# A change to a kernel

A Trainium2 kernel in raw Bass. Each change is traced through the code before it is run; then its result is given, and at the end why.

## The inputs

From the reference program:

~~~python
D_MODEL = 1024
BATCH = 1
SEQ = 256
DEPTH = 1
D_FF = 2816
A_HEADS = 8
A_HEAD_DIM = 64
A_WIDTH = A_HEADS * A_HEAD_DIM
MOBA_BLOCK = 256
MOBA_TOPK = 3
Q_CHUNK = 64
G_GROUPS = 8
G_CHUNK = 128
G_WIDTH = 512
G_GROUP_DIM = G_WIDTH // G_GROUPS
IN_WIDTH = 3 * A_WIDTH + 2 * G_WIDTH
N_BRANCHES = 2
EPS = 1e-6
N_META = 16
NORM_EPS = 1e-6
HG_HEADS = 8
HG_DK = D_MODEL // HG_HEADS
HG_DV = D_MODEL // HG_HEADS
HG_WIDTH = HG_HEADS * HG_DK
HG_CHUNK = 16
MLA_HEADS = 8
QK_NOPE = 128
QK_ROPE = 64
V_HEAD = 128
Q_LORA = 256
KV_LORA = 256
ROPE_THETA = 10000.0
ATTN_BLOCK = 128
FFN_HIDDEN = ((8 * D_MODEL + 3 * 256 - 1) // (3 * 256)) * 256
IN_SIZES = (HG_WIDTH, HG_WIDTH, HG_WIDTH, HG_WIDTH,
            Q_LORA, KV_LORA, QK_ROPE,
            D_MODEL, D_MODEL)
IN_COLS = sum(IN_SIZES)
_drawn_inputs = setup_inputs
def setup_inputs(seed=0):
    out = dict(first_inputs(seed))
    for name, value in second_inputs(seed + 1).items():
        if name != "x":
            out[name + "_2"] = value
    return out
def setup_inputs(seed=0):
    import zlib
    import numpy as np
    out = dict(_drawn_inputs(seed))
    spreads = {}
    factors = {'gmlp_ln_g': 6.617,
     'gmlp_ln_b': 8.0,
     'b_gate': 8.0,
     'b_gate_2': 8.0,
     'lb_logits_2': 16.969,
     'hg_norm_g_2': 26.184,
     'q_a_norm_g_2': 8.0,
     'kv_a_norm_g_2': 8.0,
     'mix_post_g_2': 3.463,
     'ffn_pre_g_2': 3.474,
     'ffn_post_g_2': 16.215}
    for name, (base, spread) in spreads.items():
        noise = np.random.default_rng([zlib.crc32(name.encode()), seed]).standard_normal(out[name].shape)
        drawn = base * np.exp(spread * noise) if base else spread * noise
        out[name] = __import__('jax').numpy.asarray(drawn.astype(out[name].dtype))
    for name, factor in factors.items():
        out[name] = (out[name] * factor).astype(out[name].dtype)
    return out
~~~

## The kernel

This version passes the check below. Parts that the changes do not touch are left out, as marked.

~~~python
from contextlib import ExitStack
import numpy as np
import concourse.bass as bass
from concourse import mybir
F32 = mybir.dt.float32
F32R = mybir.dt.float32r
ALU = mybir.AluOpType
ACT = mybir.ActivationFunctionType
AX_X = mybir.AxisListType.X
P = 128
D = 1024
DC = D // P
SEQ = 256
META = 16
L2 = SEQ + META
X_ROW = 320
WARM_UP = 8
X0 = META
FF = 2816
PAIRS = FF // 256
NT = SEQ // P
# ... lines 22 to 39 left out
VEC_ROWS = [("ffn1_norm", 8), ("mix_norm", 8), ("ffn2_norm", 8), ("final_norm", 8), ("mix_pre_g_2", 8),
            ("mix_post_g_2", 8), ("ffn_pre_g_2", 8), ("ffn_post_g_2", 8), ("b_gate", 16), ("b_gate_2", 16),
            ("lb_logits_2", 16), ("hg_norm_g_2", 1), ("q_a_norm_g_2", 2), ("kv_a_norm_g_2", 2)]
VEC = {}
_at = 0
for _name, _k in VEC_ROWS:
    VEC[_name] = _at
    _at += _k
NVEC = _at
# ... lines 49 to 52 left out
def constants():
# ... lines 54 to 63 left out
    for i, h in enumerate(LEVELS):
# ... lines 65 to 68 left out
SEMS = """
slab_used hi_ready lo_ready slab0_in hi0_ready lo0_ready hi1_ready lo1_ready slab1_in
x_loaded0 x_loaded1 vec_loaded id_loaded tab_loaded ws_loaded gm_loaded meta_loaded store_done
# ... lines 72 to 78 stand in the diff
gelu_done gsig_done s1_mm s1_masked s1_biased exp1_done p1_ready p1_T p1_copied pv1_mm attn_hi attn_lo
ln_stats vln_ready mixed_mm gm_ready gm_hi gm_lo merged1 merged1b half21 half_done m_hi m_lo
""".split()
# ... lines 82 to 86 left out
gsigb_done gsiga_done merged2 m2_hi m2_lo mg_done msq_done out_first mg_scaled spread h_first
""".split()
def program(nc, a, vec_d, id_d, tab_d, out):
    ctx = ExitStack()
    with ctx:
# ... lines 92 to 97 left out
        ps = ctx.enter_context(nc.psum_tensor("ps", [P, 8, 512], F32))
# ... lines 99 to 105 left out
        a_hi = sb("a_hi", [P, DC, SEQ], F32R)
        a_lo = sb("a_lo", [P, DC, SEQ], F32R)
        h = sb("h", [P, DC, SEQ], F32)
        sq = sb("sq", [P, DC, SEQ], F32)
        ar = sb("ar", [P, 17408], F32)
        tab = sb("tab", [P, TAB], F32)
        ident = sb("ident", [P, P], F32)
        vec = sb("vec", [P, NVEC], F32)
        gfp = sb("gfp", [P, DC], F32)
        fg2 = sb("fg2", [P, DC], F32)
        lb = sb("lb", [P, 6, DC], F32)
# ... lines 117 to 120 left out
        ss = sb("ss", [P, 2, L2], F32)
# ... lines 122 to 139 left out
        x_tok = view(0, NT, D)
# ... lines 141 to 226 left out
        def mixer1_act(act, split_hi, input_hi):
# ... lines 228 to 244 left out
            for i in range(26):
# ... lines 246 to 258 left out
                if i == 5:
                    act.wait_ge(s["lb_ready"], 1)
                    nc.scalar.activation(lb[:, 1:3, :], lb[:, 1:3, :], ACT.Exp).then_inc(s["lb_exp"], 1)
# ... lines 262 to 280 left out
                if i == 15:
                    act.wait_ge(s["gm_ready"], 1)
                    nc.scalar.activation(a_hi[:, 4:8, :], tA.rearrange("p (c t) -> p c t", c=4), ACT.Copy).then_inc(s["gm_hi"], 1)
                if i == 17:
                    for c in range(16):
                        act.wait_ge(s["evac"], 10 + c // 2 + 1)
                        nc.scalar.activation(gates[:, c, :], gates[:, c, :], ACT.Sigmoid,
                                             bias=vec[:, VEC["b_gate"] + c:VEC["b_gate"] + c + 1]).then_inc(s["gsig_done"], 1)
        def mixer1_dve(dve, split_lo, seq, input_lo, residual, inverse):
# ... lines 290 to 300 left out
            def spatial_weights_and_meta():
# ... lines 302 to 312 left out
                nc.vector.tensor_tensor(x_lo[:, :, SEQ:L2], meta[:, 0], x_hi[:, :, SEQ:L2].bitcast(F32),
                                        ALU.subtract).then_inc(s["meta_lo"], 1)
            def group_scores(g):
# ... lines 316 to 320 left out
                for b in range(2):
                    nc.vector.scalar_tensor_tensor(out=S1[:, 2 * b:2 * b + 2, 0:P],
                                                   in0=ps[:, 6 + b, 0:SEQ].rearrange("p (h k) -> p h k", h=2),
                                                   scalar=AD ** -0.5, in1=m0, op0=ALU.mult, op1=ALU.add).then_inc(s["s1_masked"], 1)
                nc.vector.scalar_tensor_tensor(out=S1[:, :, P:], in0=ps[:, 4:6, :].rearrange("p b (h k) -> p (b h) k", h=2),
                                               scalar=AD ** -0.5, in1=m1, op0=ALU.mult, op1=ALU.add).then_inc(s["s1_masked"], 1)
# ... lines 327 to 337 left out
            def attn_lo(g):
                dve.wait_ge(s["attn_hi"], g + 1)
                nc.vector.tensor_tensor(a_lo[:, 2 * g:2 * g + 2, :].rearrange("p c t -> p (c t)"), ps[:, 4, :],
                                        a_hi[:, 2 * g:2 * g + 2, :].rearrange("p c t -> p (c t)").bitcast(F32),
                                        ALU.subtract).then_inc(s["attn_lo"], 1)
# ... lines 343 to 348 left out
            def layer_norm_apply():
# ... lines 350 to 352 left out
                for t in range(NT):
                    nc.vector.tensor_scalar(vg[:, t, :], vg[:, t, :], small[:, 48 + 4 * t:49 + 4 * t], small[:, 60 + t:61 + t],
                                            ALU.subtract, ALU.mult).then_inc(s["vln_ready"], 1)
            def merged_lo(k, c0, c1):
                src = tA if c0 == 0 else tC[:, SEQ * (c0 - 4):SEQ * (c1 - 4)]
                dve.wait_ge(s["m_hi"], k + 1)
                nc.vector.tensor_tensor(x_lo[:, c0:c1, 0:SEQ], src.rearrange("p (c t) -> p c t", t=SEQ), x_hi[:, c0:c1, 0:SEQ].bitcast(F32),
                                        ALU.subtract).then_inc(s["m_lo"], 1)
# ... lines 361 to 372 left out
            for i in range(26):
# ... lines 374 to 388 left out
                elif i < 22:
# ... lines 390 to 395 left out
                    if i == 19:
                        dve.wait_ge(s["evac"], 20)
                        nc.vector.tensor_tensor(tA, tA, tB, ALU.add).then_inc(s["merged1"], 1)
# ... lines 399 to 401 left out
                    if i == 21:
                        dve.wait_ge(s["evac"], 21)
                        for half in range(2):
# ... lines 405 to 415 left out
                            nc.vector.tensor_tensor(tC[:, v], tC[:, v], tD[:, v], ALU.add).then_inc(s["merged1b"], 1)
# ... lines 417 to 447 left out
                if i == 15:
                    spatial_gate()
                    dve.wait_ge(s["gm_hi"], 1)
                    nc.vector.tensor_tensor(a_lo[:, 4:8, :], tA.rearrange("p (c t) -> p c t", c=4),
                                            a_hi[:, 4:8, :].bitcast(F32), ALU.subtract).then_inc(s["gm_lo"], 1)
        def mixer2_act(act, split_hi, load_table):
# ... lines 454 to 465 left out
            for src, _, dst, g in latent:
                for c in range(2):
                    k = VEC[g] + c
                    nc.scalar.activation(dst[:, c, :], src[:, c, :], ACT.Copy, scale=vec[:, k:k + 1]).then_inc(s["ac_hi"], 1)
            for i in range(2, 43):
# ... lines 471 to 474 left out
                if i >= 39:
                    j = i - 39
                    if j == 3:
                        load_table(ACT.Sqrt)
                        for c in range(2):
# ... lines 480 to 483 left out
                            nc.scalar.activation(sq[:, 6 + c, :], mixer2_out(j)[:, c, :], ACT.Square).then_inc(s["msq_done"], 1)
                            k = VEC["mix_post_g_2"] + 6 + c
                            nc.scalar.activation(mg[:, 6 + c, :], mixer2_out(j)[:, c, :], ACT.Copy,
                                                 scale=vec[:, k:k + 1]).then_inc(s["mg_done"], 1)
                        continue
                    act.wait_ge(s["slab_used"], n + i + 1)
                    nc.scalar.activation(sq[:, 2 * j:2 * j + 2, :], mixer2_out(j), ACT.Square).then_inc(s["msq_done"], 1)
                    for c in range(2):
                        k = VEC["mix_post_g_2"] + 2 * j + c
                        nc.scalar.activation(mg[:, 2 * j + c, :], mixer2_out(j)[:, c, :], ACT.Copy,
                                             scale=vec[:, k:k + 1]).then_inc(s["mg_done"], 1)
# ... lines 495 to 577 left out
                if i == 31:
                    for b in range(2):
                        act.wait_ge(s["o_final"], b + 1)
                        nc.scalar.activation(a_hi[:, 4 * b:4 * b + 4, :], q2[:, 4 * b:4 * b + 4, :], ACT.Copy).then_inc(s["o_hi"], 1)
# ... lines 582 to 585 left out
        def mixer2_dve(dve, split_lo, seq, inverse, input_lo):
# ... lines 587 to 600 left out
            def pair_scores(p):
# ... lines 602 to 607 left out
                for t, (v, src, m, _) in enumerate(parts):
                    nc.vector.scalar_tensor_tensor(out=v, in0=src, scalar=MLA_SCALE, in1=m, op0=ALU.mult, op1=ALU.add).then_inc(s["s2_masked"], 1)
# ... lines 610 to 625 left out
            def forget(j):
# ... lines 627 to 629 left out
                nc.vector.tensor_scalar(k2[:, 2 * j:2 * j + 2, :], f2[:, 2 * j:2 * j + 2, :], -1.0, 1.0, ALU.mult,
                                        ALU.add).then_inc(s["f_ready"], 1)
            def level(l):
                size = LEVELS[l]
                dve.wait_ge(s["lvl_mm"], l + 1)
                if size == 0:
                    nc.vector.tensor_tensor(q2, q2, f2[:, :, X0:], ALU.mult).then_inc(s["hg_ready"], 1)
# ... lines 637 to 675 left out
            for j, (dst, w, _, _, _, _, _) in enumerate(latent):
# ... lines 677 to 679 left out
                nc.vector.tensor_tensor(dst[:, :, w - SEQ:], acc(j, SEQ), bc(R2[:, X0:], 2), ALU.mult).then_inc(s["evac"], 1)
            for j, (_, _, sqs, _, _, _, o) in enumerate(latent):
                dve.wait_ge(s["csq_done"], j + 1)
                nc.vector.tensor_tensor(o, sqs[:, 0, :], sqs[:, 1, :], ALU.add).then_inc(s["css_ready"], 1)
            split_lo(n + 4)
            dve.wait_ge(s["evac"], E2 + 2)
            for j, (src, _, _, hi, lo, g, _) in enumerate(latent):
                for c in range(2):
                    dve.wait_ge(s["ac_hi"], 2 * j + c + 1)
                    k = VEC[g] + c
                    nc.vector.scalar_tensor_tensor(out=lo[:, c, :], in0=src[:, c, :], scalar=vec[:, k:k + 1],
                                                   in1=hi[:, c, :].bitcast(F32), op0=ALU.mult, op1=ALU.subtract).then_inc(s["ac_lo"], 1)
            for i in range(2, 43):
                if i < 39 and i not in (7, 8):
                    dve.wait_ge(s["slab_used"], n + i + 1)
                if i == 2:
                    nc.vector.tensor_tensor(k_pe[:, 0:META], ps[:, 7, SEQ:L2], R2[:, 0:META], ALU.mult)
                    nc.vector.tensor_tensor(k_pe[:, X0:], ps[:, 7, 0:SEQ], R2[:, X0:], ALU.mult).then_inc(s["evac"], 1)
# ... lines 698 to 724 left out
                elif 15 <= i < 19:
                    j = i - 15
                    nc.vector.tensor_tensor(gB[:, 2 * j:2 * j + 2, :], acc(i, SEQ), bc(R2[:, X0:], 2), ALU.mult).then_inc(s["evac"], 1)
# ... lines 728 to 734 left out
                elif 27 <= i < 31:
# ... lines 736 to 738 left out
                    nc.vector.tensor_tensor(hgs[:, 2 * j:2 * j + 2, :], acc(i, SEQ), bc(R2[:, X0:], 2), ALU.mult).then_inc(s["evac"], 1)
                elif 31 <= i < 35:
                    j = i - 31
                    nc.vector.tensor_tensor(gA[:, 2 * j:2 * j + 2, :], acc(i, SEQ), bc(R2[:, X0:], 2), ALU.mult).then_inc(s["evac"], 1)
                elif 35 <= i < 39:
# ... lines 744 to 750 left out
                    nc.vector.tensor_tensor(m, m, yb[:, 2 * j:2 * j + 2, :], ALU.add).then_inc(s["merged2"], 1)
                    dve.wait_ge(s["merged2"], j + 1)
                    dve.wait_ge(s["m2_hi"], j + 1)
                    nc.vector.tensor_tensor(x_lo[:, 2 * j:2 * j + 2, 0:SEQ], m, x_hi[:, 2 * j:2 * j + 2, 0:SEQ].bitcast(F32),
                                            ALU.subtract).then_inc(s["m2_lo"], 1)
                if i == 4:
                    for k, (dst, src) in enumerate(((r_q, r_q), (r_kv, r_kv), (rcol[:, 1, 2:5], rcol[:, 0, 2:5]))):
# ... lines 758 to 788 left out
                if i == 31:
                    dve.wait_ge(s["obc_mm"], 1)
                    dve.wait_ge(s["silu2_done"], 8)
                    k = VEC["hg_norm_g_2"]
                    for b in range(2):
                        o = q2[:, 4 * b:4 * b + 4, :]
                        seq(nc.vector.tensor_tensor(o, o, ps[:, 4 + 2 * b:6 + 2 * b, :].rearrange("p b (h t) -> p (b h) t", h=2), ALU.mult))
                        nc.vector.scalar_tensor_tensor(out=o, in0=o, scalar=vec[:, k:k + 1], in1=hgs[:, 4 * b:4 * b + 4, :],
                                                       op0=ALU.mult, op1=ALU.mult).then_inc(s["o_final"], 1)
                if i == 31:
                    for b in range(2):
# ... lines 800 to 805 stand in the diff
            dve.wait_ge(s["mg_done"], 8)
            dve.wait_ge(s["x2_done"], 2 * DC)
            for b in range(4):
                v, hb = mg[:, 2 * b:2 * b + 2, :], h[:, 2 * b:2 * b + 2, :]
                if b == 0:
                    for c in range(2):
                        nc.vector.tensor_tensor(mg[:, c, :], mg[:, c, :], r, ALU.mult).then_inc(s["mg_scaled"], 1)
                        dve.wait_ge(s["mg_scaled"], c + 1)
                        nc.vector.tensor_tensor(h[:, c, :], h[:, c, :], mg[:, c, :], ALU.add).then_inc(s[("h_first", "h_new")[c]], 1)
                    input_lo(0, g, 32, (a_hi, a_lo), chunks=(0,))
                    continue
# ... lines 817 to 826 stand in the diff
        @block.sync
        def _(sp):
            xs = a["x"][0].rearrange("(i p) d -> p i d", p=P)
            w0 = a["ffn1_w_gate"][0].rearrange("(k p) c -> p k c", p=P)[:, :, 0:256]
            for half in range(2):
                c, k = slice(512 * half, 512 * half + 512), slice(4 * half, 4 * half + 4)
                sp.dma_start(x_tok[:, :, c], xs[:, :, c]).then_inc(s[f"x_loaded{half}"], 16)
# ... lines 834 to 902 left out
            for i in range(NT):
                for b in range(2):
                    c = slice(512 * b, 512 * b + 512)
                    sp.wait_ge(s["out_copied"], 2 * i + b + 1)
                    sp.dma_start(out[0, P * i:P * (i + 1), c], out_tok[:, i, c]).then_inc(s["store_done"], 16)
            sp.wait_ge(s["store_done"], 2 * 16 * NT)
        @block.gpsimd
        def _(pool):
            chain = [0]
            def seq(ins):
                chain[0] += 1
                ins.then_inc(s["pool_chain"], 1)
                pool.wait_ge(s["pool_chain"], chain[0])
            def sum_squares(dst, src, done, base, chunks=DC):
                pool.wait_ge(s[done], base + 1)
                seq(nc.gpsimd.tensor_tensor(dst, src[:, 0, :], src[:, 1, :], ALU.add))
                for c in range(2, chunks):
                    if c % 2 == 0:
                        pool.wait_ge(s[done], base + c // 2 + 1)
                    last = nc.gpsimd.tensor_tensor(dst, dst, src[:, c, :], ALU.add)
                    if c < chunks - 1:
                        seq(last)
                last.then_inc(s["ss_ready"], 1)
            ssx = ss[:, 0, X0:]
# ... lines 927 to 930 left out
            nc.gpsimd.memset(ones[:], 1.0 / D).then_inc(s["ones_ready"], 1)
# ... lines 932 to 946 left out
            seq(nc.gpsimd.tensor_tensor(vg, vg, ln_g.unsqueeze(1).to_broadcast([P, NT, GW]), ALU.mult))
            nc.gpsimd.tensor_tensor(vg, vg, ln_b.unsqueeze(1).to_broadcast([P, NT, GW]), ALU.add).then_inc(s["vln_ready"], 1)
            pool.wait_ge(s["mean_done"], 2)
            sum_squares(ssx, sq, "sq_done", 8)
            pool.wait_ge(s["mean_done"], 3)
            sum_squares(ssx, sq, "sq_done", 12)
            pool.wait_ge(s["tab_loaded"], 16)
            pool.wait_ge(s["ss_ready"], 4)
            cos_x = tab[:, T_COS + X0:T_COS + L2].unsqueeze(1).to_broadcast([P, 2, SEQ])
            sin_x = tab[:, T_SIN + X0:T_SIN + L2].unsqueeze(1).to_broadcast([P, 2, SEQ])
            for part, (v, sw, cos, sin) in enumerate(((k_pe, k_sw, tab[:, T_COS:T_COS + L2], tab[:, T_SIN:T_SIN + L2]),
                                                      (q_pe[:, 0:2, :], q_sw[:, 0:2, :], cos_x, sin_x),
                                                      (q_pe[:, 2:4, :], q_sw[:, 2:4, :], cos_x, sin_x))):
                if part == 0:
                    pool.wait_ge(s["evac"], E2 + 3)
                    for d, r in ((0, 32), (32, 0), (64, 96), (96, 64)):
                        seq(nc.gpsimd.tensor_copy(sw[d:d + 32], v[r:r + 32]))
                else:
                    pool.wait_ge(s["swapped"], 4 * part)
                seq(nc.gpsimd.tensor_tensor(v, v, cos, ALU.mult))
                seq(nc.gpsimd.tensor_tensor(sw, sw, sin, ALU.mult))
                nc.gpsimd.tensor_tensor(v, v, sw, ALU.add).then_inc(s["rope_done"], 1)
# ... lines 969 to 971 left out
            for l in range(1, len(LEVELS)):
                size = LEVELS[l]
                f = f2[:, :, (0 if size < META else X0):].rearrange("p h (b two s) -> p h b two s", two=2, s=size)
# ... lines 975 to 982 left out
            fg = vec[:, VEC["final_norm"]:]
            for c in range(DC):
                nc.gpsimd.tensor_scalar(h[:, c, :], h[:, c, :], fg[:, c:c + 1], None, ALU.mult).then_inc(s["x2_done"], 1)
            pool.wait_ge(s["x2_done"], DC)
            for c in range(DC):
# ... lines 988 to 994 stand in the diff
            warmed = [0]
            def load_table(func):
                nc.scalar.activation(warm[:, warmed[0]:warmed[0] + 1], ones[:, 0:1], func)
                warmed[0] += 1
            act.dma_start(ident[:], id_d).then_inc(s["id_loaded"], 16)
# ... lines 1000 to 1018 left out
            def squares(b):
                nc.scalar.activation(sq[:, 2 * b:2 * b + 2, :], h[:, 2 * b:2 * b + 2, :], ACT.Square).then_inc(s["sq_done"], 1)
            def input_hi(dst, g, base, bs=range(4), late=False):
                for b in bs:
                    act.wait_ge(s["h_new"], base + b + 1)
                    for c in (2 * b, 2 * b + 1):
                        nc.scalar.activation(dst[:, c, :], h[:, c, :], ACT.Copy, scale=g[:, c:c + 1]).then_inc(s["xhi_done"], 1)
                    if not late:
                        squares(b)
            def root(mean, src, dst=std[:, 0, X0:], loaded=False):
# ... lines 1029 to 1075 left out
            act.wait_ge(s["ones_ready"], 1)
            load_table(ACT.Square)
            act.wait_ge(s["vec_ready"], 1)
            g = vec[:, VEC["ffn1_norm"]:]
            def first_squares(b):
                act.wait_ge(s["xlo_done"], 2 * b + 2)
                nc.scalar.activation(sq[:, 2 * b:2 * b + 2, :], pair(ps[:, 4 + b, :]), ACT.Square).then_inc(s["sq_done"], 1)
            for b in range(4):
                act.wait_ge(s["x_T"], b + 1)
                for c in (2 * b, 2 * b + 1):
                    nc.scalar.activation(x_hi[:, c, 0:SEQ], first_rows(c), ACT.Copy, scale=g[:, c:c + 1]).then_inc(s["xhi_done"], 1)
# ... lines 1087 to 1123 left out
            for c in range(2):
                act.wait_ge(s[("h_first", "h_new")[c]], (1, 17)[c])
                nc.scalar.activation(a_hi[:, c, :], h[:, c, :], ACT.Copy, scale=g[:, c:c + 1]).then_inc(s["xhi_done"], 1)
# ... lines 1127 to 1133 left out
            for i in range(NT):
                act.wait_ge(s["hT_T"], i + 1)
                nc.scalar.copy(out_tok[:, i, :], ps[:, 2 * i:2 * i + 2, :].rearrange("p b c -> p (b c)")).then_inc(s["hT_copied"], 1)
            pg = vec[:, VEC["ffn_post_g_2"]:]
            for b in range(4):
# ... lines 1139 to 1142 left out
                nc.scalar.activation(sq[:, 2 * b:2 * b + 2, :].rearrange("p c t -> p (c t)"), ps[:, 4 + b, :],
                                     ACT.Square).then_inc(s["ysq_done"], 1)
                for c in range(2):
                    nc.scalar.activation(yg[:, 2 * b + c, :], ps[:, 4 + b, SEQ * c:SEQ * c + SEQ], ACT.Copy,
                                         scale=pg[:, 2 * b + c:2 * b + c + 1]).then_inc(s["yg_done"], 1)
            root(7, token_means(), rcol[:, 0, 0:2], loaded=True)
        @block.vector
        def _(dve):
            chain = [0]
            def seq(ins):
                chain[0] += 1
                ins.then_inc(s["dve_chain"], 1)
                dve.wait_ge(s["dve_chain"], chain[0])
            def split_lo(n, it=None):
# ... lines 1157 to 1170 left out
                nc.vector.tensor_tensor(o, i, b.bitcast(F32), ALU.subtract).then_inc(s["lo_ready"], 1)
            def input_lo(b, g, base, dst=(x_hi[:, :, 0:SEQ], x_lo[:, :, 0:SEQ]), chunks=(0, 1)):
                for c in (2 * b + j for j in chunks):
                    dve.wait_ge(s["xhi_done"], base + c + 1)
                    nc.vector.scalar_tensor_tensor(out=dst[1][:, c, :], in0=h[:, c, :], scalar=g[:, c:c + 1],
                                                   in1=dst[0][:, c, :].bitcast(F32), op0=ALU.mult,
                                                   op1=ALU.subtract).then_inc(s["xlo_done"], 1)
            def inverse(k, dst=rstd[:, 0, X0:], src=std[:, 0, X0:]):
                dve.wait_ge(s["std_ready"], k)
                nc.vector.reciprocal(dst, src).then_inc(s["rstd_ready"], 1)
            bc2 = rstd[:, 0, X0:].unsqueeze(1).to_broadcast([P, 2, SEQ])
            def ffn(f, rstd_count, lookahead=True):
# ... lines 1183 to 1197 left out
                def hidden_lo(J, it=None):
                    dve.wait_ge(s["hidden"], up(J + 1, it, 2))
                    dve.wait_ge(s["hid_hi_done"], up(J + 1, it, 2))
                    nc.vector.tensor_tensor(hidden_part(f, 1, J), pair(hid), hidden_part(f, 0, J).bitcast(F32),
                                            ALU.subtract).then_inc(s["hid_lo_done"], 1)
# ... lines 1203 to 1212 left out
                dve.wait_ge(s["rstd_ready"], rstd_count)
                gate_out(J0, n, first=True)
                split_lo(n + 3)
# ... lines 1216 to 1221 stand in the diff
                split_lo(n + 5)
                hidden_both(J0 + 1)
                split_lo(n + 6)
                hidden_lo(J0 + 1)
                split_lo(n + 7)
# ... lines 1227 to 1232 stand in the diff
                        hidden(J0 + 3 + b, n + 9 + 3 * b, it)
                        split_lo(n + 10 + 3 * b + 3, it)
                last = n + FFN_SLABS - 1
# ... lines 1236 to 1241 left out
            def residual(b, scale, y=None):
                hb = h[:, 2 * b:2 * b + 2, :]
                nc.vector.scalar_tensor_tensor(out=hb, in0=pair(ps[:, 4 + b, :]) if y is None else y, scalar=scale, in1=hb,
                                               op0=ALU.mult, op1=ALU.add).then_inc(s["h_new"], 1)
            def add_squares2(b):
                dve.wait_ge(s["sq_done"], 12 + b + 1)
                ss2 = ss[:, 1, X0:]
                for c in (2 * b, 2 * b + 1):
                    if c == 0:
                        seq(nc.vector.tensor_scalar(ss2, sq[:, c, :], fg2[:, c:c + 1], None, ALU.mult))
                    else:
                        seq(nc.vector.scalar_tensor_tensor(out=ss2, in0=sq[:, c, :], scalar=fg2[:, c:c + 1], in1=ss2,
                                                           op0=ALU.mult, op1=ALU.add))
                if b == 3:
                    dve.wait_ge(s["ss_ready"], 4)
                    nc.vector.scalar_tensor_tensor(out=ss2, in0=ss[:, 0, X0:], scalar=EPS, in1=ss2,
                                                   op0=ALU.mult, op1=ALU.add).then_inc(s["ss2_ready"], 1)
            def ffn_residual(f, g, base, sums=lambda b: None):
# ... lines 1260 to 1266 left out
                def rows_lo(b):
                    dve.wait_ge(s["h_new"], base // 2 + b + 1)
                    input_lo(b, g, base)
# ... lines 1270 to 1283 left out
            nc.vector.tensor_copy(vec[:], ps[:, 0, 0:NVEC]).then_inc(s["vec_ready"], 1)
            dve.wait_ge(s["vec_ready"], 1)
            def tokens_in(b):
                dve.wait_ge(s["sq_done"], b + 1)
                nc.vector.tensor_copy(h[:, 2 * b:2 * b + 2, :].rearrange("p c t -> p (c t)"), ps[:, 4 + b, :]).then_inc(s["h_new"], 1)
# ... lines 1289 to 1295 stand in the diff
                dve.wait_ge(s["hi0_ready" if b < 3 else "hi_ready"], b + 1 if b < 3 else 1)
                w = slice(SLAB // 4 * b, SLAB // 4 * b + SLAB // 4)
                nc.vector.tensor_tensor(w_lo[:, 0, w], stage[:, 0, w], w_hi[:, 0, w].bitcast(F32),
                                        ALU.subtract).then_inc(s["lo0_ready" if b < 3 else "lo_ready"], 1)
            for c in range(2):
                dve.wait_ge(s["hi_ready" if c else "hi1_ready"], 1 + c)
                o, b, i = (wview(v, 1, DC)[:, :, P * c:P * c + P] for v in (w_lo, w_hi, stage))
# ... lines 1303 to 1319 stand in the diff
            mixer1_dve(dve, split_lo, seq, input_lo, residual, inverse)
            ffn(1, 5)
            ffn_residual(1, gfp, 24, add_squares2)
            split_lo(N_MIX2 + 2)
            mixer2_dve(dve, split_lo, seq, inverse, input_lo)
            ffn(2, 9, lookahead=False)
            ssx = ss[:, 0, X0:]
            for b in range(4):
                dve.wait_ge(s["ysq_done"], b + 1)
                for c in (2 * b, 2 * b + 1):
                    if c == 0:
                        continue
                    op = nc.vector.tensor_tensor(ssx, sq[:, 0, :] if c == 1 else ssx, sq[:, c, :], ALU.add)
                    if c < DC - 1:
                        seq(op)
            op.then_inc(s["ss_ready"], 1)
            inverse(10, rcol[:, 1, 0:2], rcol[:, 0, 0:2])
            dve.wait_ge(s["rstd_ready"], 10)
            for i in range(NT):
                for b in range(2):
                    dve.wait_ge(s["yg_T"], 1)
                    o = out_tok[:, i, 512 * b:512 * b + 512]
                    nc.vector.scalar_tensor_tensor(out=o, in0=ps[:, 2 * i + b, :], scalar=rcol[:, 1, i:i + 1], in1=o,
                                                   op0=ALU.mult, op1=ALU.add).then_inc(s["out_copied"], 1)
        @block.tensor
        def _(pe):
            def products(o, wh, wl, xh, xl, start, stop, skip=False):
# ... lines 1347 to 1352 stand in the diff
                if n == 0:
                    pe.wait_ge(s["lo0_ready"], 1)
                else:
                    slab_ready(n, it)
                wh, wl = wview(w_hi, n, DC), wview(w_lo, n, DC)
                if parts_base is not None:
                    for k in range(DC):
                        if n == 0 and k in (2, 4):
                            pe.wait_ge(s["lo0_ready"], k // 2 + 1)
                        if n == 0 and k == 6:
                            slab_ready(n)
                        pe.wait_ge(s[parts], parts_base + counts[k])
# ... lines 1365 to 1370 stand in the diff
                    for k in range(DC):
                        last = products(outs[c], wh[:, k, P * c:P * c + P], wl[:, k, P * c:P * c + P],
                                        src[0][:, k, :], src[1][:, k, :], k == 0, k == DC - 1)
# ... lines 1374 to 1423 left out
            def mean_mm(k, o, width=SEQ):
                pe.wait_ge(s["ss_ready"], k)
# ... lines 1426 to 1431 left out
            def late_mean(k, squares_done, o):
                pe.wait_ge(s["ss_ready"], k)
# ... lines 1434 to 1437 left out
                nc.tensor.matmul(o, ones[:], sq[:, DC - 1, :], start=False, stop=True).then_inc(s["mean_done"], 1)
            def keep_busy(bank, count):
                for _ in range(count):
                    nc.tensor.matmul(ps[:, bank, 0:SEQ], ones[:], tab[:, T_COS:T_COS + SEQ], start=True, stop=True)
            def token_sums(k, squares_done):
                pe.wait_ge(s["ss_ready"], k)
# ... lines 1444 to 1603 left out
            def mixer2():
# ... lines 1605 to 1751 left out
                def means():
                    pe.wait_ge(s["ss_ready"], 4)
                    pe.wait_ge(s["ss2_ready"], 1)
                    nc.tensor.matmul(ps[:, 4, 0:SEQ], ones[:], ss[:, 0, X0:], start=True, stop=True)
                    nc.tensor.matmul(ps[:, 5, 0:L2], ones[:], ss[:, 1, :], start=True, stop=True).then_inc(s["mean_done"], 1)
                first_slabs(n, [[ps[:, 0, 0:SEQ], ps[:, 1, 0:SEQ]], [ps[:, 2, 0:L2], ps[:, 3, 0:L2]]], [xs, xf], 24, means, late=True)
                for i in range(2, 43):
# ... lines 1759 to 1782 left out
                    elif i < 39:
# ... lines 1784 to 1789 left out
                        src = (a_hi, a_lo) if 23 <= i < 27 or i >= 35 else xs
# ... lines 1791 to 1797 left out
                    if i == 3:
                        pe.wait_ge(s["evac"], E2 + 2)
                        pe.wait_ge(s["css_ready"], 2)
                        nc.tensor.matmul(ps[:, 2, 0:SEQ], ones[:], ss[:, 0, X0:], start=True, stop=True)
                        nc.tensor.matmul(ps[:, 3, 0:L2], ones[:], ss[:, 1, :], start=True, stop=True)
                        for j, t in enumerate(TILES):
                            last = nc.tensor.matmul(ps[:, 6, 2 * j:2 * j + 2], ss[:, 1, t:t + P], ones[:, 0:2], start=True, stop=True)
# ... lines 1805 to 1830 left out
                    if i == 31:
                        pe.wait_ge(s["orec_ready"], 1)
                        pe.wait_ge(s["o_ready"], 2)
                        for r in range(2):
                            for j in range(4):
                                m = slice(32 * j, 32 * j + 32)
                                last = nc.tensor.matmul(ps[:, 4 + j, SEQ * r:SEQ * r + SEQ],
# ... lines 1838 to 1858 stand in the diff
            pe.wait_ge(s["id_loaded"], 16)
            pe.wait_ge(s["vec_loaded"], 16)
# ... lines 1861 to 1876 stand in the diff
            mixer2()
            ffn(2, 32, 6, 9)
            for k in range(4):
                if k == 3:
                    pe.wait_ge(s["ss_ready"], 7)
                    for i in range(NT):
                        last = nc.tensor.matmul(ps[:, 4, SEQ + 2 * i:SEQ + 2 * i + 2], ss[:, 0, X0 + P * i:X0 + P * i + P], ones[:, 0:2],
                                                start=True, stop=True)
                    last.then_inc(s["mean_done"], 1)
                pe.wait_ge(s["yg_done"], 2 * k + 2)
                if k == 0:
                    pe.wait_ge(s["hT_copied"], 2)
                for c in (2 * k, 2 * k + 1):
                    for i in range(NT):
                        last = nc.tensor.transpose(ps[:, 2 * i + c // 4, P * (c % 4):P * (c % 4) + P], yg[:, c, P * i:P * i + P], ident[:])
            last.then_inc(s["yg_T"], 1)
_INS = [
    "x", "ffn1_norm", "ffn1_w_gate", "ffn1_w_up", "ffn1_w_down", "mix_norm", "w_in", "gmlp_ln_g", "gmlp_ln_b",
    "gmlp_w_s", "gmlp_b_s", "w_branch_attn", "w_branch_gmlp", "w_gate", "b_gate", "w_out", "ffn2_norm",
    "ffn2_w_gate", "ffn2_w_up", "ffn2_w_down", "final_norm", "meta_tokens_2", "w_in_2", "b_gate_2",
    "lb_logits_2", "hg_norm_g_2", "w_hg_o_2", "q_a_norm_g_2", "w_q_b_2", "kv_a_norm_g_2", "w_kv_b_2",
    "w_mla_o_2", "w_out_2", "mix_pre_g_2", "mix_post_g_2", "ffn_pre_g_2", "ffn_post_g_2", "w_ffn_in_2",
    "w_ffn_out_2"]
def kernel(**inputs):
# ... lines 1901 to 1908 left out
    packed = [name for name, _ in VEC_ROWS]
# ... lines 1910 to 1913 left out
    vec_d = give("vectors", np.concatenate([np.asarray(inputs[name]).reshape(-1, P) for name, _ in VEC_ROWS]))
# ... lines 1915 to 1920 left out
~~~

## The check

Each version is built for the chip and then run in the instruction-level simulator with its race detector on. The run must end, and the outputs must be finite and agree with the reference within bounds. A version can fail by a data race, a semaphore race, a deadlock, NaN or inf, wrong values, a read of memory that it has not written, or a refusal by the build. The simulator fills memory that was never written with NaN and refuses most reads of bytes that still belong to an earlier tile.

## Change 1, to the kernel above

~~~diff
--- before.py
+++ after.py
@@ -72,7 +72,7 @@
 vec_T x_T meta_T ws_T vec_ready ones_ready gfp_ready ws_masked ws_T_copied lb_exp lb_ready meta_T_copied meta_hi meta_lo
 h_new xhi_done xlo_done sq_done ss_ready mean_done std_ready rstd_ready
 y_bank gate_scaled silu_done up_scaled hidden hid_hi_done hid_lo_done evac
-hT_T hT_copied yg_done ysq_done yg_T out_copied
+hT_T hT_copied yg_done ysq_done yg_T out_copied msum_ready
 dve_chain dve_chain2 pool_chain
 """.split()
 SEMS1 = """
@@ -800,6 +800,9 @@
                         dve.wait_ge(s["o_hi"], b + 1)
                         nc.vector.tensor_tensor(a_lo[:, 4 * b:4 * b + 4, :], q2[:, 4 * b:4 * b + 4, :],
                                                 a_hi[:, 4 * b:4 * b + 4, :].bitcast(F32), ALU.subtract).then_inc(s["o_lo"], 1)
+            dve.wait_ge(s["ss_ready"], 5)
+            dve.wait_ge(s["msq_done"], 4)
+            nc.vector.tensor_tensor(ss[:, 0, X0:], ss[:, 0, X0:], sq[:, DC - 2, :], ALU.add).then_inc(s["msum_ready"], 1)
             inverse(8, rcol[:, 1, 0:2], rcol[:, 0, 0:2])
             dve.wait_ge(s["spread"], 1)
             r, g = ps[:, 0, 0:SEQ], vec[:, VEC["ffn_pre_g_2"]:]
@@ -817,10 +820,10 @@
                 nc.vector.tensor_tensor(v, v, bc(r, 2), ALU.mult).then_inc(s["mg_scaled"], 1)
                 if b == 1:
                     input_lo(0, g, 32, (a_hi, a_lo), chunks=(1,))
+                else:
+                    input_lo(b - 1, g, 32, (a_hi, a_lo))
                 dve.wait_ge(s["mg_scaled"], b + 2)
                 nc.vector.tensor_tensor(hb, hb, v, ALU.add).then_inc(s["h_new"], 1)
-                if b > 1:
-                    input_lo(b - 1, g, 32, (a_hi, a_lo))
             input_lo(3, g, 32, (a_hi, a_lo))
             split_lo(n + 45)
         block = ctx.enter_context(nc.Block())
@@ -988,7 +991,13 @@
                 nc.gpsimd.tensor_tensor(h[:, c, :], h[:, c, :], rstd[:, 0, X0:], ALU.mult).then_inc(s["x2_done"], 1)
             sum_squares(ssx, sq, "msq_done", 0, DC - 2)
             pool.wait_ge(s["rstd_ready"], 8)
-            sum_squares(ssx, sq, "sq_done", 16)
+            ssw = ss[:, :, X0:]
+            pool.wait_ge(s["sq_done"], 18)
+            seq(nc.gpsimd.tensor_tensor(ssw, sq[:, 0:2, :], sq[:, 2:4, :], ALU.add))
+            for b in (2, 3):
+                pool.wait_ge(s["sq_done"], 17 + b)
+                seq(nc.gpsimd.tensor_tensor(ssw, ssw, sq[:, 2 * b:2 * b + 2, :], ALU.add))
+            nc.gpsimd.tensor_tensor(ssx, ss[:, 0, X0:], ss[:, 1, X0:], ALU.add).then_inc(s["ss_ready"], 1)
             pool.wait_ge(s["mean_done"], 6)
         @block.scalar
         def _(act):
@@ -1216,6 +1225,9 @@
                 up_out(J0, n + 1, first=True)
                 hidden_both(J0)
                 hidden_lo(J0)
+                if f == 0:
+                    tokens_in(1)
+                    tokens_in(2)
                 split_lo(n + 4)
                 gate_out(J0 + 1, n + 2)
                 up_out(J0 + 1, n + 3)
@@ -1227,6 +1239,8 @@
                 gate(J0 + 2, n + 5)
                 hidden(J0 + 2, n + 6)
                 split_lo(n + 10)
+                if f == 0:
+                    small_vectors()
                 with dve.Fori(0, (PAIRS - 5) // 2) as it:
                     for b in range(2):
                         gate(J0 + 3 + b, n + 8 + 3 * b, it)
@@ -1289,7 +1303,7 @@
             g = vec[:, VEC["ffn1_norm"]:]
             for b in range(4):
                 for c in (2 * b, 2 * b + 1):
-                    dve.wait_ge(s["xhi_done"], 2 * b + 2)
+                    dve.wait_ge(s["xhi_done"], c + 1 if b == 0 else 2 * b + 2)
                     nc.vector.scalar_tensor_tensor(out=x_lo[:, c, 0:SEQ], in0=first_rows(c), scalar=g[:, c:c + 1],
                                                    in1=x_hi[:, c, 0:SEQ].bitcast(F32), op0=ALU.mult,
                                                    op1=ALU.subtract).then_inc(s["xlo_done"], 1)
@@ -1303,17 +1317,17 @@
                 nc.vector.tensor_tensor(o, i, b.bitcast(F32), ALU.subtract).then_inc(s["lo_ready" if c else "lo1_ready"], 1)
             tokens_in(3)
             split_lo(2)
-            for b in range(3):
-                tokens_in(b)
-            l0 = vec[:, VEC["lb_logits_2"]:VEC["lb_logits_2"] + DC]
-            l1 = vec[:, VEC["lb_logits_2"] + DC:VEC["lb_logits_2"] + 2 * DC]
-            seq(nc.vector.tensor_tensor(lb[:, 0, :], l0, l1, ALU.max))
-            seq(nc.vector.tensor_tensor(lb[:, 1, :], l0, lb[:, 0, :], ALU.subtract))
-            nc.vector.tensor_tensor(lb[:, 2, :], l1, lb[:, 0, :], ALU.subtract).then_inc(s["lb_ready"], 1)
-            nc.vector.tensor_tensor(fg2[:], vec[:, VEC["final_norm"]:VEC["final_norm"] + DC],
-                                    vec[:, VEC["final_norm"]:VEC["final_norm"] + DC], ALU.mult).then_inc(s["gfp_ready"], 1)
-            nc.vector.tensor_tensor(gfp[:], vec[:, VEC["final_norm"]:VEC["final_norm"] + DC],
-                                    vec[:, VEC["mix_pre_g_2"]:VEC["mix_pre_g_2"] + DC], ALU.mult).then_inc(s["gfp_ready"], 1)
+            tokens_in(0)
+            def small_vectors():
+                l0 = vec[:, VEC["lb_logits_2"]:VEC["lb_logits_2"] + DC]
+                l1 = vec[:, VEC["lb_logits_2"] + DC:VEC["lb_logits_2"] + 2 * DC]
+                seq(nc.vector.tensor_tensor(lb[:, 0, :], l0, l1, ALU.max))
+                seq(nc.vector.tensor_tensor(lb[:, 1, :], l0, lb[:, 0, :], ALU.subtract))
+                nc.vector.tensor_tensor(lb[:, 2, :], l1, lb[:, 0, :], ALU.subtract).then_inc(s["lb_ready"], 1)
+                nc.vector.tensor_tensor(fg2[:], vec[:, VEC["final_norm"]:VEC["final_norm"] + DC],
+                                        vec[:, VEC["final_norm"]:VEC["final_norm"] + DC], ALU.mult).then_inc(s["gfp_ready"], 1)
+                nc.vector.tensor_tensor(gfp[:], vec[:, VEC["final_norm"]:VEC["final_norm"] + DC],
+                                        vec[:, VEC["mix_pre_g_2"]:VEC["mix_pre_g_2"] + DC], ALU.mult).then_inc(s["gfp_ready"], 1)
             ffn(0, 1)
             ffn_residual(0, vec[:, VEC["mix_norm"]:], 8)
             split_lo(N_MIX1 + 2)
@@ -1347,6 +1361,13 @@
                 nc.tensor.matmul(o, wl, xh, start=start, stop=False, skip_group_check=skip)
                 nc.tensor.matmul(o, wh, xl, start=False, stop=False, skip_group_check=skip)
                 return nc.tensor.matmul(o, wh, xh, start=False, stop=stop, skip_group_check=skip)
+            def turn_x(c):
+                pe.wait_ge(s[f"x_loaded{c // 4}"], 16)
+                for i in range(NT):
+                    last = nc.tensor.transpose(ps[:, 4 + c // 2, SEQ * (c % 2) + P * i:SEQ * (c % 2) + P * i + P],
+                                               x_tok[:, i, P * c:P * c + P], ident[:])
+                if c % 2:
+                    last.then_inc(s["x_T"], 1)
             def slab_ready(n, it=None):
                 pe.wait_ge(s["lo_ready"], up(n + 1, it))
             def feature_slab(n, outs, src=(x_hi[:, :, 0:SEQ], x_lo[:, :, 0:SEQ]), it=None, parts_base=None, parts="xlo_done", counts=range(1, DC + 1), first_done=None):
@@ -1365,6 +1386,9 @@
                         for c in range(2):
                             last = products(outs[c], wh[:, k, P * c:P * c + P], wl[:, k, P * c:P * c + P],
                                             src[0][:, k, :], src[1][:, k, :], k == 0, k == DC - 1, skip=True)
+                        if n == 0 and k == 0:
+                            for c in range(4, DC):
+                                turn_x(c)
                     last.then_inc(s["slab_used"], 1)
                     return
                 for c in range(2):
@@ -1838,21 +1862,20 @@
                                                         ident[m, 32 * j + r:32 * j + r + 1].to_broadcast([32, P]), std[m, 0, 0:SEQ],
                                                         start=True, stop=True)
                         last.then_inc(s["obc_mm"], 1)
-                pe.wait_ge(s["ss_ready"], 5)
-                pe.wait_ge(s["msq_done"], 4)
-                for j, v in enumerate((ss[:, 0, X0:], sq[:, DC - 2, :], sq[:, DC - 1, :])):
-                    if j == 2:
+                pe.wait_ge(s["msum_ready"], 1)
+                for j, v in enumerate((ss[:, 0, X0:], sq[:, DC - 1, :])):
+                    if j == 1:
                         pe.wait_ge(s["msq_done"], 5)
                     for t in range(NT):
                         last = nc.tensor.matmul(ps[:, 4 + t, SEQ:SEQ + 2], v[:, P * t:P * t + P], ones[:, 0:2],
-                                                start=j == 0, stop=j == 2)
+                                                start=j == 0, stop=j == 1)
                 last.then_inc(s["mean_done"], 1)
-                keep_busy(1, 2)
+                keep_busy(1, 1)
                 pe.wait_ge(s["rstd_ready"], 8)
                 for i in range(NT):
                     last = nc.tensor.matmul(ps[:, 0, P * i:P * i + P], rcol[:, 1, i:i + 1].to_broadcast([P, P]), ident[:], start=True, stop=True)
                 last.then_inc(s["spread"], 1)
-                keep_busy(1, 7)
+                keep_busy(1, 5)
             pe.wait_ge(s["ones_ready"], 1)
             for _ in range(WARM_UP):
                 nc.tensor.matmul(ps[:, 1, 0:P], ones[:], ones[:], start=True, stop=True)
@@ -1861,16 +1884,11 @@
             nc.tensor.transpose(ps[:, 0, 0:NVEC], vrows[0:NVEC, :], ident[0:NVEC, 0:NVEC]).then_inc(s["vec_T"], 1)
             for c in range(DC):
                 if c == 4:
-                    for _ in range(WARM_UP):
+                    for _ in range(WARM_UP - 1):
                         nc.tensor.matmul(ps[:, 1, 0:P], ones[:], ident[:], start=True, stop=True)
-                pe.wait_ge(s[f"x_loaded{c // 4}"], 16)
-                for i in range(NT):
-                    last = nc.tensor.transpose(ps[:, 4 + c // 2, SEQ * (c % 2) + P * i:SEQ * (c % 2) + P * i + P],
-                                               x_tok[:, i, P * c:P * c + P], ident[:])
-                if c % 2:
-                    last.then_inc(s["x_T"], 1)
-            pe.wait_ge(s["ones_ready"], 1)
-            pe.wait_ge(s["vec_ready"], 1)
+                    pe.wait_ge(s["vec_ready"], 1)
+                    break
+                turn_x(c)
             ffn(0, 0, 1, 1)
             mixer1()
             ffn(1, 16, 3, 5)
~~~

### Trace

1. The hunks, in diff order.
- Semaphore `msum_ready` is added.
- mixer2 DVE tail: adds sq chunk 6 into `ss[:, 0, X0:]`.
- mixer2 DVE tail: `input_lo(b - 1, ...)` moves ahead of the `h` add.
- Pool: the last `sum_squares` becomes pairwise sums over `ss[:, :, X0:]`.
- DVE `ffn`: for f == 0 it calls `tokens_in(1)`, `tokens_in(2)` and later `small_vectors()`.
- DVE first split: the `xhi_done` wait becomes `c + 1` for b == 0 (PSUM bank 4).
- DVE start: only `tokens_in(0)` stays after `split_lo(2)`; the small vectors become a function.
- PE: `turn_x` is factored out; chunks 4 to 7 are turned inside slab 0 at k == 0 (banks 6 and 7).
- PE mixer2 tail: waits `msum_ready`, sums two terms instead of three, fewer `keep_busy`.
- PE start: breaks at c == 4 after `vec_ready`; one warm-up matmul fewer; the second `ones_ready` wait goes.

2. `msum_ready`. Does the DVE add see finished operands? `sum_squares(ssx, sq, "msq_done", 0, DC - 2)` covers chunks 0 to 5 after `msq_done` 1, 2, 3 and supplies the increment that the old PE waited for as `ss_ready` 5. `msq_done` 4 is chunk 6, since j == 3 increments once per chunk; 5 is chunk 7. The DVE waits `ss_ready` 5 and `msq_done` 4, then adds `sq[:, 6]`. The PE waits `msum_ready` 1, then uses `ss` with j = 0 as start and, after `msq_done` 5, `sq[:, 7]` with j = 1 as stop. The sum still has eight chunks. The add stands before `inverse(8, ...)`, so the mean it feeds is not awaited first. Closed by those waits.

3. Pool pairwise sum. With base 16, pair b is complete at `sq_done` 17 + b. The first add needs pairs 0 and 1: the wait is 18. Then b = 2 waits 19 and b = 3 waits 20. `ssw` [P, 2, 256] gathers even chunks in row 0 and odd in row 1, and the last add joins them with one `ss_ready`, as before. Are old readers of `ss` finished? `rstd_ready` 8 follows the mean formed from row 0 by PE, and row 1's printed mixer2 reads at means and i == 3 precede that matmul on PE, whose matmuls complete in program order. Each partial add goes through `seq`. Both operands are SBUF, legal for GpSimd.

4. Moved `input_lo`. Can the DVE wait for work that needs its own later add? At b = 2 it handles chunks 2 and 3, waiting `xhi_done` 35 and 36. Those ACT products need the `h` pair 1, whose add was issued at b = 1. At b = 3 chunks 4 and 5 need pair 2, added at b = 2. The following wait `mg_scaled` b + 2 is 4 at b = 2: two from b = 0, one from b = 1, one here. The count holds. ACT lines 1127 to 1133 are left out, but the dependency is on earlier adds only.

5. Deferred `tokens_in(1)` and `tokens_in(2)` read banks 5 and 6. Could a down product overwrite those banks first? The slab numbers run gate 0, up 1, gate 2, up 3, then `gate(J0 + 2, n + 5)`, so slab 4 is the first down slab. `split_lo(n + 4)` follows both copies on the DVE, and PE's `slab_ready(4)` needs that split's `lo_ready`. The DVE is strict FIFO, so the copies precede it. The mean's bank and any early `h_new` wait in `ffn` are in omitted lines; no printed line shows a cycle.

6. `small_vectors`. The closure name is bound before `ffn(0, 1)` calls it. `lb_ready` is consumed in mixer1 at i == 5, and the printed use of `fg2` and `gfp` is in the second ffn's residual. The `seq` numbering follows the traced order. Nothing printed needs these vectors sooner.

7. `turn_x`. Is x chunk 4 needed before slab 0 reaches k = 0? That trip waits `lo0_ready` 1 and the first `xlo_done`; the DVE makes both at b = 0 from `x_T` 1 and `hi0_ready` 1. `x_T` 1 and 2 come from chunks 0 to 3 before the break. After k = 0, chunks 4 to 7 give `x_T` 3 and 4, before k = 4 needs them. The producer of `hi0_ready` is omitted. Transposes write banks 6 and 7; their bit clearing stays in those banks, away from slab 0's accumulators on the reading that banks 4 to 7 hold x. `ones_ready` is still waited ahead of the first warm-up, and `vec_ready` still guards bank 0.

8. The relaxed wait `dve.wait_ge(s["xhi_done"], c + 1 if b == 0 else 2 * b + 2)`. At c = 0 the data dependency holds: `x_hi[:, 0]` is written by ACT's first increment. What is ACT doing then? Its loop `for c in (2 * b, 2 * b + 1)` has no wait between c = 0 and c = 1. So after increment 1 it reads `first_rows(1)` while the DVE reads `first_rows(0)`. By the transposes, chunks 0 and 1 are columns 0:256 and 256:512 of `ps[:, 4]`: the same bank, all 128 partitions.

9. Does two readers matter? The Trainium skill (PSUM) states that ScalarE and VectorE in one bank and quadrant at once raise a collision, reads against reads and disjoint columns included, and that colliding readers mostly get wrong data. Before, both DVE reads waited `xhi_done` 2, after ACT's second read. Now for c = 0 the wait is 1, and nothing makes ACT's c = 1 read wait for the DVE.

10. Is the exclusion maintained elsewhere? `first_squares` waits `xlo_done` 2b + 2 before reading the bank, though it uses no `x_lo`; `tokens_in` waits `sq_done` b + 1 before copying the bank, though it uses no `sq`. Both waits order reader against reader by bank, and `x_T` counts whole banks. For b = 1 to 3 the old wait remains, so the exposed pair is bank 4, c = 0 on DVE against c = 1 on ACT.

11. Weighing: the sums, counts and moved transposes close on printed waits, with some ffn lines unseen. The bank 4 overlap is unordered on every schedule and comes at the start of the run. The forecast is a PSUM bank conflict; the remaining doubt is whether the detector flags two reads.

Verdict before the run: it fails with a data race (chance of passing: 27 in 100).

### Result

The version failed with a data race.

~~~text
PsumBankConflict: PSUM bank conflict (core 0): DVE READ(ps) and the earlier Activation READ(ps) both use PSUM bank 4, partitions 0-31, and nothing orders them: the earlier instruction is Activation instruction #5 and engine DVE is only synchronized with Activation instructions through #4.
Prior Instruction I-590 : ACT Activation out=[dt.float32r@x_hi_set+320:[[2560, 128], [1, 256]]] in=[dt.float32@ps_set+2304:[[4096, 128], [1, 256]], 0, dt.float32@vec_set+1:[[117, 128], [1, 1]], 0] func=ActivationFunctionType.Copy  update:S[xhi_done]++1
Current Instruction I-1593 : DVE TensorScalarPtr wait:S[xhi_done]>=1 out=[dt.float32r@x_lo_set:[[2560, 128], [1, 256]]] in=[dt.float32@ps_set+2048:[[4096, 128], [1, 256]], dt.float32@vec_set:[[117, 128], [1, 1]], dt.float32@x_hi_set:[[2560, 128], [1, 256]]] op0=AluOpType.mult reverse0=False op1=AluOpType.subtract reverse1=False apply_transpose=False is_tensor_scalar_addr=False is_scalar_tensor_tensor=True is_tensor_tensor_scan=False negate_second_output=False  update:S[xlo_done]++1
~~~

## Trying a fix

Step 8 found this fault. Activation instruction #5, I-590, is the c = 1 read of bank 4 at ps_set+2304; I-1593 is the DVE's c = 0 read at ps_set+2048, released by xhi_done>=1. Restoring the wait for 2 orders it after both ACT reads.

~~~diff
--- before.py
+++ after.py
@@ -1304,5 +1304,5 @@
             for b in range(4):
                 for c in (2 * b, 2 * b + 1):
-                    dve.wait_ge(s["xhi_done"], c + 1 if b == 0 else 2 * b + 2)
+                    dve.wait_ge(s["xhi_done"], 2 * b + 2)
                     nc.vector.scalar_tensor_tensor(out=x_lo[:, c, 0:SEQ], in0=first_rows(c), scalar=g[:, c:c + 1],
                                                    in1=x_hi[:, c, 0:SEQ].bitcast(F32), op0=ALU.mult,
~~~

With xhi_done 2 both ACT copies of bank 4 are complete before the DVE reads it, and first_squares still waits xlo_done 2, so the readers take turns. No count changes and ACT's second copy waits on nothing that the DVE issues at or after the restored wait, so no cycle appears. The risk is a fault hidden behind this early stop: the deferred tokens_in copies, the late turn_x transposes, or the Pool sums over row 1 of ss, whose other users are partly in left-out lines. Chance of passing: 66 in 100.

The patched version passed the check.

The run confirms that the restored wait removes the bank conflict and that the rest of the change passes the check together; the patched version was not run on a chip, and no run tested another hunk alone. The patch cures the fault. It gives up the overlap of the DVE's chunk 0 read with ACT's chunk 1 read, which is itself the fault.

## Why change 1 failed

The PSUM page of the Trainium skill decides this: ScalarE and VectorE may not use one bank and quadrant at once, reads against reads included. Before the change, `2 * b + 2` made both DVE reads of a bank wait for both ACT reads, though the first needs just one chunk of `x_hi`. A chip would be harmed whenever the reads overlap: the skill reports `PSUM_COLLISION` and mostly wrong data for colliding readers. No chip run is shown.

The trace in hindsight. The forecast of a failure was right, and steps 8 and 9 decided it; both hold.

The doubt in step 11, whether two reads are flagged, is settled: they are. The patched version keeps the changes of steps 2 to 7 and passes, so no fault in them showed in this check. No run tested any of them alone. Steps 4 and 5 leaned partly on left-out lines, and step 7 also on a producer of `hi0_ready` that is unprinted; the pass does not show what those lines hold.

To carry over. When a semaphore wait is relaxed to the exact chunk an engine needs, check which chunks share a PSUM bank and quadrant: a wait that looks too strong for the data may also be keeping two engines' accesses to them apart, reads against reads included.
